# A transformer layer with differential attention, gated convolution and feed-forward

A Trainium2 kernel in Tile, and a series of changes to it. Each change is traced through the code, then its result is given.

The kernel runs one layer over 2048 sample rows and 128 prompt rows. It forms the conditioned scales and shifts from `cond` and `w_ada` alongside the q, k and v products for nine row groups, and spills the split halves to DRAM tiles. Attention follows for four heads, while the generator `filler` feeds TensorE with the gated convolution and the output projection through `pump`. The feed-forward part then runs in two chunks with accumulators in SBUF. Most operands of the large products are kept as an F32R part `h` and a residual `l`, and the framework derives all semaphore waits and slot releases from the order in which the code reads and writes each tile.

## The inputs

The reference program's inputs, by name, type and shape:

~~~text
x_prompt: float32 [1, 128, 1024]
x_sample: float32 [1, 2048, 1024]
cache_k: float32 [1, 1, 128, 4, 128]
cache_v: float32 [1, 1, 128, 4, 128]
c: float32 [1, 1024]
c_ctx: float32 [1024]
w_ada: float32 [1, 1024, 6144]
b_ada: float32 [1, 6144]
g_attn_pre: float32 [1, 1024]
g_attn_post: float32 [1, 1024]
g_ffn_pre: float32 [1, 1024]
g_ffn_post: float32 [1, 1024]
w_in: float32 [1, 1024, 3072]
conv_w: float32 [1, 3, 512]
conv_b: float32 [1, 512]
lambda_q1: float32 [1, 64]
lambda_k1: float32 [1, 64]
lambda_q2: float32 [1, 64]
lambda_k2: float32 [1, 64]
g_subln: float32 [1, 128]
w_out: float32 [1, 1024, 1024]
w_ffn_in: float32 [1, 1024, 5632]
w_ffn_out: float32 [1, 2816, 1024]
~~~

## The kernel

This version passes the check below.

~~~python
from contextlib import ExitStack
import concourse.bass as bass
import concourse.tile as tile
from concourse import mybir
from concourse.masks import make_identity
from concourse._compat import with_exitstack
F32 = mybir.dt.float32
F32R = mybir.dt.float32r
BF16 = mybir.dt.bfloat16
AF = mybir.ActivationFunctionType
ALU = mybir.AluOpType
AX = mybir.AxisListType
PSUM = bass.MemoryType.PSUM
DRAM = bass.MemoryType.DRAM
P = 128
D = 1024
KT = 8
NLAT = 2048
NT = 16
NALL = 2176
NH = 4
FF = 2816
NF = 22
EPS = 1e-6
SCALE = 0.125
ONE_MINUS_LI = 0.8
LI = 0.2
KC = ((0, 436), (436, 436), (872, 436), (1308, 436), (1744, 432))
SUB = 384
POOLW = 960
WLV = (2,)
LATER = "GGV"
RAWS, PER, FIRST = 6, 2, "VG"
RATE = (670, 1500)
CHUNK = ((0, 1, 2, 8, 3), (4, 5, 6, 7))
@with_exitstack
def layer(ctx, tc, x_prompt, x_sample, cache_k, cache_v, cond, w_ada, b_ada, gcol,
          w_qkv, w_bcx, convc, lams, g_subln, w_out, w_fi, w_fo, rope,
          y_prompt, y_sample, state_k, state_v):
    nc = tc.nc
    V, S, G, T = nc.vector, nc.scalar, nc.gpsimd, nc.tensor
    const = ctx.enter_context(tc.tile_pool(name="const", bufs=1))
    dram = ctx.enter_context(tc.tile_pool(name="dram", bufs=1, space=DRAM))
    ident = const.tile([P, P], F32, name="ident")
    make_identity(nc, ident)
    identr = const.tile([P, P], F32R, name="identr")
    V.tensor_copy(identr, ident)
    mhalf = const.tile([P, 2], F32, name="mhalf")
    V.memset(mhalf, -0.5)
    mone = const.tile([P, 2], F32, name="mone")
    V.memset(mone, -1.0)
    ud = [dram.tile([2, P, KT, 256], F32, name=f"ud{i}") for i in range(9)]
    kd = [dram.tile([NH, 2, P, w], F32, name=f"kd{w}") for w in (1792, 384)]
    kpd = dram.tile([NH, 2, P, P], F32, name="kpd")
    qd = [dram.tile([NH, 2, 64, 2, 256], F32, name=f"qd{i}") for i in range(9)]
    vd = dram.tile([18, P, NH, 256], F32, name="vd")
    mixh = [dram.tile([NH, 2, P, 256], F32, name=f"mixh{i}") for i in range(9)]
    mixc = dram.tile([4, 2, P, NALL], F32, name="mixc")
    x2d = [dram.tile([P, D], F32, name=f"x2d{i}") for i in range(17)]
    u2d = [dram.tile([2, P, KT, P], F32, name=f"u2d{i}") for i in range(8)]
    ggd = dram.tile([4, D], F32, name="ggd")
    def dma(out, in_):
        out, in_ = (x.bitcast(F32) if x.dtype == F32R else x for x in (out, in_))
        with tc.issue_after(behind[0]) if behind else ExitStack():
            return nc.sync.dma_start(out, in_).ins
    behind = []
    def split(h, l, src, eng=None):
        S.copy(h, src)
        (eng or V).tensor_tensor(l, src, h.bitcast(F32), op=ALU.subtract)
    def rsqrt_mean(pool, ss, n, width, name, eng=None):
        r = pool.tile([P, width], F32, tag=name, name=name, bufs=2)
        (eng or V).tensor_scalar(r, ss, 1.0 / n, EPS, op0=ALU.mult, op1=ALU.add)
        G.tensor_tensor(r, r, mhalf[:, :width], op=ALU.pow)
        return r
    gc = const.tile([P, 4, KT], F32, name="gc")
    dma(gc, gcol)
    modc = const.tile([P, 4, 2, KT], F32, name="modc")
    cw = const.tile([P, 4, 4], F32, name="cw")
    g08 = const.tile([P, P], F32, name="g08")
    neglam = const.tile([P, 1], F32, name="neglam")
    r2s = const.tile([P, 17], F32, name="r2s")
    def pool(name, **kw):
        st = ExitStack()
        return st, st.enter_context(tc.tile_pool(name=name, reuse_waits="tile", **{"bufs": 1, **kw}))
    x_wq, wp = pool("wqv", side="left")
    x_p1, p1 = pool("p1", side="left")
    x_wk, wk = pool("wk", side="right")
    x_cb, cbp = pool("cbp", side="right")
    x_ad, ad = pool("ad0", side="right")
    x_psu, psu = pool("psu", space=PSUM, bufs=2)
    x_psk, psk = pool("psk", space=PSUM, bufs=2)
    x_psq, psq = pool("psq", space=PSUM, bufs=4)
    cb = cbp.tile([P, 2, D], F32, name="cb")
    bc = p1.tile([P, 48], F32, name="bc")
    mc = p1.tile([P, 48, 2], F32, name="mc")
    gates = p1.tile([P, 2, 2, KT], F32, name="gates")
    def cond_load(c):
        dma(cb[:, c, :], cond[c].partition_broadcast(P))
        S.activation(cb[:, c, :], cb[:, c, :], AF.Silu)
    first = {}
    def ada_load(b):
        raw = ad.tile([P, D], F32, tag="raw", name="raw", bufs=RAWS if b < 16 else 4)
        first[b] = dma(raw, w_ada[b])
        return raw
    def ada_sum(b, raw, c, eng):
        if eng is V:
            junk = cbp.tile([P, D], BF16, tag="jv", name="jv")
            V.scalar_tensor_tensor(junk, raw, 1.0, cb[:, c, :], op0=ALU.mult, op1=ALU.mult,
                                   accum_out=mc[:, b, c:c + 1])
        else:
            prod = cbp.tile([P, D], F32, tag="prod", name="prod", bufs=1)
            G.tensor_tensor(prod, raw, cb[:, c, :], op=ALU.mult)
            S.activation(prod, prod, AF.Copy, accum_out=mc[:, b, c:c + 1])
    def ada_cols(i, kt, cs):
        b = 8 * i + 2 * kt
        V.tensor_scalar(modc[:, i + 1, cs, kt], mc[:, b, cs], bc[:, b:b + 1], None, op0=ALU.add)
        V.tensor_scalar(modc[:, i, cs, kt], mc[:, b + 1, cs], bc[:, b + 1:b + 2], 1.0, op0=ALU.add, op1=ALU.add)
        V.tensor_scalar(modc[:, i, cs, kt], modc[:, i, cs, kt], gc[:, i // 2, kt:kt + 1], None, op0=ALU.mult)
    def ada_first(kt):
        raws = [ada_load(2 * kt + j) for j in range(2)]
        with tc.high_priority(offset=400):
            for j in range(2):
                ada_sum(2 * kt + j, raws[j], 0, V)
            ada_cols(0, kt, slice(0, 1))
        if kt == 0:
            cond_load(1)
        for j in range(2):
            ada_sum(2 * kt + j, raws[j], 1, V if FIRST[j] == "V" else G)
        ada_cols(0, kt, slice(1, 2))
    def ada_later(b):
        raw = ada_load(b)
        ada_sum(b, raw, 0, V)
        ada_sum(b, raw, 1, V if LATER[b % len(LATER)] == "V" else G)
        if b < 32:
            if b % 2:
                ada_cols(2, (b - 16) // 2, slice(0, 2))
            return
        which, k = divmod(b - 32, KT)
        V.tensor_scalar(gates[:, which, :, k], mc[:, b, :], bc[:, b:b + 1], gc[:, 2 + which, k:k + 1],
                        op0=ALU.add, op1=ALU.mult)
        if b == 47:
            ps = psu.tile([P, 512], F32, tag="psu", name="gt")
            T.transpose(ps[:32, :P], gates.rearrange("p w c k -> p (w c k)"), ident)
            gt = p1.tile([32, P], F32, name="gt")
            S.copy(gt, ps[:32, :P])
            dma(ggd.rearrange("w (k n) -> (w k) n", n=P), gt)
    wh, wl = {}, {}
    def qkv_weights(kt, js):
        raw = ad.tile([P, 2, 512], F32, tag="rawq", name="rawq", bufs=3)
        dma(raw[:, :len(js)], w_qkv[kt][:, js[0]:js[-1] + 1])
        for n, j in enumerate(js):
            pw = wk if j == 1 else wp
            h = pw.tile([P, 512], F32R, name=f"wh{j}_{kt}")
            l = pw.tile([P, 512], F32R, name=f"wl{j}_{kt}")
            split(h, l, raw[:, n, :], V if j in WLV else G)
            wh[j, kt], wl[j, kt] = h, l
    def norm_rows(src):
        xt = p1.tile([P, D], F32, tag="xt", name="xt", bufs=4)
        dma(xt, src)
        junk = p1.tile([P, D], BF16, tag="junk", name="junk")
        ss = p1.tile([P, 1], F32, tag="ss", name="ss", bufs=2)
        S.activation(junk, xt, AF.Square, accum_out=ss)
        r = rsqrt_mean(p1, ss, D, 1, "rr")
        G.tensor_scalar(xt, xt, r, 1.0, op0=ALU.mult, op1=ALU.mult)
        return xt
    def group_rows(gi):
        if gi == 8:
            return [norm_rows(x_prompt)]
        return [norm_rows(x_sample[(2 * gi + i) * P:(2 * gi + i + 1) * P, :]) for i in range(2)]
    def u_part(xs, gi, kk, between=None):
        n, c = len(xs), int(gi == 8)
        w = n * P
        up = psu.tile([P, 512], F32, tag="psu", name="up")
        ut = p1.tile([P, 2, 256], F32, tag="ut", name="ut", bufs=2)
        h = p1.tile([P, 2, 256], F32R, tag="uh", name="uh", bufs=6)
        l = p1.tile([P, 2, 256], F32R, tag="ul", name="ul", bufs=6)
        for a in range(2):
            kt = 2 * kk + a
            for i in range(n):
                T.transpose(up[:, a * 256 + i * P:a * 256 + (i + 1) * P],
                            xs[i][:, kt * P:(kt + 1) * P], ident)
            V.tensor_scalar(ut[:, a, :w], up[:, a * 256:a * 256 + w],
                            modc[:, 0, c, kt:kt + 1], modc[:, 1, c, kt:kt + 1],
                            op0=ALU.mult, op1=ALU.add)
            if between:
                split(h[:, a, :w], l[:, a, :w], ut[:, a, :w])
                between(kt, h[:, a, :], l[:, a, :])
        if not between:
            split(h[:, :, :w], l[:, :, :w], ut[:, :, :w])
        dma(ud[gi][0, :, 2 * kk:2 * kk + 2, :w], h[:, :, :w])
        dma(ud[gi][1, :, 2 * kk:2 * kk + 2, :w], l[:, :, :w])
        return [(h[:, a, :], l[:, a, :]) for a in range(2)]
    def qkv_mm(pq, u, i, j, kt):
        sl = slice(i * P, (i + 1) * P)
        T.matmul(pq, u[kt][0][:, sl], wh[j, kt], start=(kt == 0), stop=False)
        T.matmul(pq, u[kt][0][:, sl], wl[j, kt], start=False, stop=False)
        T.matmul(pq, u[kt][1][:, sl], wh[j, kt], start=False, stop=(kt == 7))
    def stack(st_list, dst, flip):
        n = len(st_list)
        for a in range(4):
            tp = psk.tile([P, 512], F32, tag="psk", name="tp")
            tv = tp.rearrange("p (m t) -> p m t", m=2)
            for m in range(2):
                for i, st in enumerate(st_list):
                    T.transpose(tp.bitcast(F32R)[:, m * 256 + i * P:m * 256 + (i + 1) * P],
                                st[:, 2 * a + m, :], identr)
            o = p1b.tile([P, 2, 256], F32R, tag="sto", name="sto", bufs=2)
            if a % 2 == flip:
                S.copy(o[:, :, :n * P], tv[:, :, :n * P])
            else:
                V.tensor_copy(o[:, :, :n * P], tv[:, :, :n * P])
            dst(a, o, n * P)
    def heads_split(src):
        st = p1b.tile([P, 8, P], F32R, tag="st", name="st", bufs=3)
        sv = src.rearrange("p (m d) -> p m d", m=8)
        split(st[:, :, 0:64], st[:, :, 64:128], sv)
        return st
    def v_split(src, kt):
        vt = p1b.tile([P, NH, 256], F32R, tag="vt", name="vt")
        sv = src.rearrange("p (h d) -> p h d", h=NH)
        split(vt[:, :, 0:128], vt[:, :, 128:256], sv)
        dma(vd[kt], vt)
    def k_store(cols):
        def f(a, o, n):
            part, c0 = (kd[0], cols) if cols < 1792 else (kd[1], cols - 1792)
            dma(part[a, :, :, c0:c0 + n].rearrange("m p t -> p m t"), o[:, :, :n])
        return f
    def q_store(i):
        def f(a, o, n):
            for s in range(2):
                dma(qd[i][a, s, :, :, :n], o[s * 64:(s + 1) * 64, :, :n])
        return f
    def kp_store(a, o, n):
        dma(kpd[a].rearrange("m p t -> p m t"), o[:, :, :n])
    def rotated(pq, rt, i):
        t1 = p1b.tile([P, 512], F32, tag="t1", name="t1", bufs=2)
        t2 = p1b.tile([P, 512], F32, tag="t2", name="t2")
        cosb = rt[:, i, 0, :].unsqueeze(1).to_broadcast([P, 8, 64])
        V.tensor_tensor(t1.rearrange("p (m d) -> p m d", m=8),
                        pq.rearrange("p (m d) -> p m d", m=8), cosb, op=ALU.mult)
        t2v = t2.rearrange("p (m x f d) -> p f m x d", m=8, x=2, f=2)
        pqv = pq.rearrange("p (m x f d) -> p f m x d", m=8, x=2, f=2)
        sinv = rt[:, i, 1, :].rearrange("p (x f d) -> p f x d", x=2, f=2)
        for f in range(2):
            V.tensor_tensor(t2v[:, f], pqv[:, 1 - f],
                            sinv[:, f].unsqueeze(1).to_broadcast([P, 8, 2, 16]), op=ALU.mult)
        G.tensor_tensor(t1, t1, t2, op=ALU.add)
        return t1
    def qkv_out(pq, gi, i, j, rt, sts):
        if gi == 8 and j > 0:
            so = p1b.tile([P, 512], F32, tag="t1", name="so", bufs=2)
            V.tensor_copy(so, pq)
            dma(state_k if j == 1 else state_v, so)
        if j == 2:
            v_split(pq, 2 * gi + i if gi < 8 else 17)
        else:
            sts.append(heads_split(pq if gi == 8 else rotated(pq, rt, i)))
    def out_stack(gi, j, sts):
        if j == 0:
            stack(sts, q_store(gi), 0)
        elif j == 1:
            stack(sts, k_store(gi * 256) if gi < 8 else kp_store, 1)
    u = {0: {}}
    pq0 = {(i, 1): psk.tile([P, 512], F32, tag="psk", name="pq0") for i in range(2)}
    for i in range(2):
        pq0[i, 0] = psq.tile([P, 512], F32, tag="psq", name="pq0")
    cond_load(0)
    dma(bc, b_ada)
    ada_first(0)
    xs = group_rows(0)
    qkv_weights(0, (0, 1))
    def follow(kt, h, l):
        u[0][kt] = (h, l)
        if kt < 7:
            ada_first(kt + 1)
            qkv_weights(kt + 1, (0, 1))
        for (i, j), pq in pq0.items():
            qkv_mm(pq, u[0], i, j, kt)
    for kk in range(4):
        u_part(xs, 0, kk, follow)
    behind.append(first[13])
    for kt in range(KT):
        qkv_weights(kt, (2,))
    x_ad.close()
    x_ad, ad = pool("ad1", side="right")
    x_pb, p1b = pool("p1b", side="left")
    lt = ad.tile([P, 4, 64], F32, name="lt")
    dma(lt, lams.partition_broadcast(P))
    V.tensor_tensor(lt[:, 0:2, :], lt[:, 0:4:2, :], lt[:, 1:4:2, :], op=ALU.mult)
    ls = ad.tile([P, 2], F32, name="ls")
    V.tensor_reduce(ls, lt[:, 0:2, :], axis=AX.X, op=ALU.add)
    S.activation(ls, ls, AF.Exp)
    V.tensor_tensor(neglam, ls[:, 0:1], ls[:, 1:2], op=ALU.subtract)
    V.tensor_scalar(neglam, neglam, LI, -1.0, op0=ALU.add, op1=ALU.mult)
    dma(cw, convc)
    dma(g08, g_subln.partition_broadcast(P))
    V.tensor_scalar(g08, g08, ONE_MINUS_LI, None, op0=ALU.mult)
    V.tensor_scalar(ls[:, 0:1], neglam, 0.0, None, op0=ALU.mult)
    V.tensor_scalar(g08, g08, ls[:, 0:1], None, op0=ALU.add)
    def qkv_group(gi, mid):
        n = 1 if gi == 8 else 2
        rt = None
        if gi < 8:
            rt = p1.tile([P, 2, 2, 64], F32, tag="rt", name="rt", bufs=2)
            dma(rt, rope[gi])
        for j in (1, 0, 2):
            sts = []
            for i in range(n):
                if gi == 0 and j < 2:
                    pq = pq0[i, j]
                else:
                    pq = psq.tile([P, 512], F32, tag="psq", name="pq")
                    for kt in range(KT):
                        qkv_mm(pq, u[gi], i, j, kt)
                qkv_out(pq, gi, i, j, rt, sts)
            mid[j]()
            out_stack(gi, j, sts)
            if j == 1 and "k" in mid:
                mid["k"]()
    def cached():
        ck = p1b.tile([P, 512], F32, tag="t1", name="ck", bufs=2)
        dma(ck, cache_k)
        stack([heads_split(ck)], k_store(NLAT), 0)
        cv = p1b.tile([P, 512], F32, tag="t1", name="cv", bufs=2)
        dma(cv, cache_v)
        v_split(cv, 16)
    hb = {}
    def heads_begin():
        nonlocal x_pk, pk, x_fw, pfw
        x_wk.close()
        x_pk, pk = pool("pk", side="right")
        x_fw, pfw = pool("pfw", side="right")
        hb["q"] = load_q(0, 0, 256)
        hb["k"] = load_keys(0)
        bcx_weights(0)
    def load_q(h, i, w):
        qt = pk.tile([P, 2, 2, 256], F32R, tag="qt", name="qt", bufs=2)
        src = qd[i][h, :, :, :, :w].rearrange("s d m t -> d s m t")
        for s in range(2):
            for r in range(2):
                dma(qt[r * 64:(r + 1) * 64, s, :, :w], src[:, s])
        return qt
    def load_keys(h):
        km = []
        for m in range(2):
            kt_ = pk.tile([P, NALL], F32R, tag="km", name="km", bufs=3)
            dma(kt_[:, :1792], kd[0][h, m])
            dma(kt_[:, 1792:], kd[1][h, m])
            km.append(kt_)
        kp = pk.tile([P, 2, P], F32R, tag="kp", name="kp")
        dma(kp, kpd[h].rearrange("m p t -> p m t"))
        return km, kp
    wb = {}
    x_pk = pk = x_fw = pfw = None
    def bcx_weights(g):
        for m in (1, 2, 0):
            h = pfw.tile([P, KT, P], F32R, tag=f"bh{m}", name="bh")
            l = pfw.tile([P, KT, P], F32R, tag=f"bl{m}", name="bl")
            for kk in range(2):
                raw = pfw.tile([P, 4, P], F32, tag="braw", name="braw")
                dma(raw, w_bcx[g, :, m, 4 * kk:4 * kk + 4])
                split(h[:, 4 * kk:4 * kk + 4], l[:, 4 * kk:4 * kk + 4], raw)
            wb[m] = (h, l)
    order = [0, 1, 2, 8, 3, 4, 5, 6, 7]
    ada_work = list(range(16, 48))
    rows = {}
    for n, gi in enumerate(order):
        nxt = order[n + 1] if n < 8 else None
        def rows_step():
            if nxt is not None:
                rows[nxt] = group_rows(nxt)
            for b in ada_work[:PER]:
                ada_later(b)
            del ada_work[:PER]
        def part_step(a):
            if nxt is not None:
                u.setdefault(nxt, [])
                for kk in (0, 1) if a == 0 else (2, 3):
                    u[nxt] += u_part(rows[nxt], nxt, kk)
            for b in ada_work[:PER]:
                ada_later(b)
            del ada_work[:PER]
        steps = {1: rows_step, 0: lambda: part_step(0), 2: lambda: part_step(1)}
        if nxt is None:
            steps["k"] = heads_begin
        qkv_group(gi, steps)
        behind.clear()
        if n == 0:
            cached()
        if n == 6:
            x_ad.close()
            x_cb.close()
    for x in (x_psq, x_psk, x_psu, x_pb, x_p1, x_wq):
        x.close()
    x_pa, pa = pool("pa", side="left")
    x_fu, pf = pool("pfu", side="right")
    x_pss, pss = pool("pss", space=PSUM, bufs=3, side="left")
    x_pst, pst = pool("pst", space=PSUM, bufs=2, side="right")
    x_psf, psf = pool("psf", space=PSUM, side="right", bufs=2)
    x_pso, pso = pool("pso", space=PSUM, side="right")
    ecount = [0]
    def e_tile():
        ecount[0] += 1
        if x_fu is not None and ecount[0] % 6 == 0:
            return pf.tile([P, NALL], F32, tag="e", name="e")
        return pa.tile([P, NALL], F32, tag="e", name="e", bufs=5)
    def softmaxes(qt, nq, km, kcs):
        nk = sum(n for _, n in kcs)
        sm = pa.tile([P, 2, 2], F32, tag="sm", name="sm", bufs=3)
        r = pa.tile([P, 2, 2], F32, tag="r", name="r", bufs=3)
        out = []
        for t in range(nq):
            e = []
            for m in range(2):
                et = e_tile()
                mx = pa.tile([P, 5], F32, tag="mx", name="mx", bufs=4)
                for ci, (k0, n) in enumerate(kcs):
                    ps = pss.tile([P, 512], F32, tag="s", name="s")
                    for s in range(2):
                        mm = T.matmul(ps[:, :n], qt[:, s, m, t * P:(t + 1) * P], km[m][:, k0:k0 + n],
                                      start=(s == 0), stop=(s == 1))
                        marks.append(mm.ins)
                    V.tensor_scalar(et[:, k0:k0 + n], ps[:, :n], SCALE, None, op0=ALU.mult, op1=ALU.max,
                                    accum_out=mx[:, ci:ci + 1])
                    pump()
                nm = pa.tile([P, 1], F32, tag="nm", name="nm", bufs=4)
                V.tensor_reduce(nm, mx[:, :len(kcs)], axis=AX.X, op=ALU.max, negate=True)
                S.activation(et[:, :nk], et[:, :nk], AF.Exp, bias=nm, scale=1.0, accum_out=sm[:, t, m:m + 1])
                e.append(et)
            V.reciprocal(r[:, t, :], sm[:, t, :])
            wt = pa.tile([P, 1], F32, tag="wt", name="wt", bufs=3)
            V.tensor_scalar(wt, r[:, t, 1:2], neglam, sm[:, t, 0:1], op0=ALU.mult, op1=ALU.mult)
            V.tensor_scalar(wt, wt, 1e30, -1e30, op0=ALU.min, op1=ALU.max)
            cut = nk - (POOLW if nk > 128 else 0)
            if cut < nk:
                G.tensor_scalar(e[1][:, cut:nk], e[1][:, cut:nk], wt, 1.0, op0=ALU.mult, op1=ALU.mult)
                G.tensor_tensor(e[0][:, cut:nk], e[0][:, cut:nk], e[1][:, cut:nk], op=ALU.add)
            V.scalar_tensor_tensor(e[0][:, :cut], e[1][:, :cut], wt, e[0][:, :cut],
                                   op0=ALU.mult, op1=ALU.add)
            out.append(e[0])
        return out, r
    def values(h, i, ar, vts, nkt):
        a, r0 = ar
        nq = len(a)
        w = nq * P
        o = pso.tile([P, 256], F32, tag="o", name="o")
        todo = []
        def products(k0, nn, ah, al):
            for j in range(nn):
                k = k0 + j
                vh, vl = vts[k][:, 0:128], vts[k][:, 128:256]
                T.matmul(o[:, :w], vh, ah[:, j, :w], start=(k == 0), stop=False)
                T.matmul(o[:, :w], vl, ah[:, j, :w], start=False, stop=False)
                T.matmul(o[:, :w], vh, al[:, j, :w], start=False, stop=(k == nkt - 1))
        for k0 in range(0, nkt, 2):
            nn = min(2, nkt - k0)
            tp = pst.tile([P, 2, 256], F32, tag="t", name="t")
            for j in range(nn):
                for t in range(nq):
                    T.transpose(tp[:, j, t * P:(t + 1) * P], a[t][:, (k0 + j) * P:(k0 + j + 1) * P], ident)
            ah = pa.tile([P, 2, 256], F32R, tag="ath", name="ath", bufs=3)
            al = pa.tile([P, 2, 256], F32R, tag="atl", name="atl", bufs=3)
            split(ah[:, :nn, :w], al[:, :nn, :w], tp[:, :nn, :w])
            todo.append((k0, nn, ah, al))
            if k0 in (2, 8) and post:
                post.pop(0)()
            if len(todo) > 2:
                products(*todo.pop(0))
            pump()
        while todo:
            products(*todo.pop(0))
        while post:
            post.pop(0)()
        ot = pa.tile([P, 256], F32, tag="ot", name="ot", bufs=2)
        S.copy(ot[:, :w], o[:, :w])
        oc = pa.tile([P, 2, 2, P], F32R, tag="oc", name="oc", bufs=2)
        def normed():
            tq = pst.tile([P, 2, 256], F32, tag="t", name="tq")
            for t in range(nq):
                T.transpose(tq[:, 0, t * P:(t + 1) * P], ot[:, t * P:(t + 1) * P], ident)
            on = pa.tile([P, 2, P], F32, tag="on", name="on", bufs=2)
            S.copy(on[:, :nq], tq[:, 0, :w].rearrange("p (t d) -> p t d", t=nq))
            ss = pa.tile([P, 2], F32, tag="oss", name="oss", bufs=2)
            junk = pa.tile([P, P], F32, tag="ojunk", name="ojunk")
            for t in range(nq):
                S.activation(junk, on[:, t, :], AF.Square, scale=r0[:, t, 0:1], accum_out=ss[:, t:t + 1])
            rr = rsqrt_mean(pa, ss[:, :nq], P, nq, "orr", G)
            G.tensor_tensor(rr, rr, r0[:, :nq, 0], op=ALU.mult)
            for t in range(nq):
                V.scalar_tensor_tensor(on[:, t, :], on[:, t, :], rr[:, t:t + 1], g08,
                                       op0=ALU.mult, op1=ALU.mult)
            split(oc[:, 0, :nq], oc[:, 1, :nq], on[:, :nq])
        def stored():
            tm = pst.tile([P, 2, 256], F32, tag="t", name="tm")
            for s in range(2):
                for t in range(nq):
                    T.transpose(tm.bitcast(F32R)[:, s, t * P:(t + 1) * P], oc[:, s, t, :], identr)
            mt = pa.tile([P, 2, 256], F32R, tag="mt", name="mt")
            S.copy(mt[:, :, :w], tm[:, :, :w])
            dma(mixh[i][h, :, :, :w].rearrange("s p t -> p s t"), mt[:, :, :w])
        post.extend([normed, stored])
    carry = {}
    def bcx_load(ci):
        uts = []
        w = 256 if ci < 7 else 384
        for kk in range(4):
            parts = [pf.tile([P, 2, 384], F32R, tag=f"fu{s}", name="fu", bufs=5) for s in range(2)]
            for s, x in enumerate(parts):
                dma(x[:, :, :256], ud[ci][s, :, 2 * kk:2 * kk + 2, :])
                if ci == 7:
                    dma(x[:, :, 256:], ud[8][s, :, 2 * kk:2 * kk + 2, :P])
            uts += [[x[:, a, :w] for x in parts] for a in range(2)]
        return uts
    def bcx(g, ci, uts):
        w = 256 if ci < 7 else 384
        segs = [(ci, 0, 256)] + [(8, 256, P)] * (ci == 7)
        def gemm(out, m):
            h, l = wb[m]
            for kt in range(KT):
                if kt and kt % 2 == 0:
                    yield 6 * w
                T.matmul(out, h[:, kt, :], uts[kt][0], start=(kt == 0), stop=False)
                T.matmul(out, h[:, kt, :], uts[kt][1], start=False, stop=False)
                T.matmul(out, l[:, kt, :], uts[kt][0], start=False, stop=(kt == 7))
        def bank(name):
            return psf.tile([P, 2, 256], F32, tag="f", name=name).rearrange("p a t -> p (a t)")
        pc = bank("fc")
        px = pc[:, 256:] if ci < 7 else bank("fx")
        yield from gemm(pc[:, :w], 1)
        yield 6 * w
        yield from gemm(px[:, :w], 2)
        cs_ = pf.tile([P, 384], F32, tag="cs", name="cs_")
        S.copy(cs_[:, :w], pc[:, :w])
        zs = []
        for tok, c0, n in segs:
            z = pf.tile([P, 260], F32, tag="z", name="z", bufs=3)
            if tok in (0, 8):
                G.memset(z[:, 0:2], 0.0)
            else:
                G.tensor_copy(z[:, 0:2], carry["z"][:, 256:258])
            V.tensor_tensor(z[:, 2:2 + n], cs_[:, c0:c0 + n], px[:, c0:c0 + n], op=ALU.mult)
            if tok >= 7:
                G.memset(z[:, 2 + n:3 + n], 0.0)
            zs.append(z)
        carry["z"] = zs[0]
        pb_ = bank("fb")
        yield 6 * w
        yield from gemm(pb_[:, :w], 0)
        bts = []
        for tok, c0, n in segs:
            bt = pf.tile([P, 260], F32, tag="bt", name="bt", bufs=3)
            if tok in (0, 8):
                G.memset(bt[:, 0:1], 0.0)
            else:
                G.tensor_copy(bt[:, 0:1], carry["b"][:, 256:257])
            S.copy(bt[:, 1:1 + n], pb_[:, c0:c0 + n])
            bts.append(bt)
        carry["b"] = bts[0]
        for (tok, c0, n), z, bt in zip(segs, zs, bts):
            n += tok >= 7
            y = pf.tile([P, 260], F32, tag="y", name="y")
            y2 = pf.tile([P, 260], F32, tag="y2", name="y2")
            G.tensor_scalar(y[:, :n], z[:, 0:n], cw[:, g, 0:1], cw[:, g, 3:4], op0=ALU.mult, op1=ALU.add)
            for k in (1, 2):
                G.tensor_scalar(y2[:, :n], z[:, k:k + n], cw[:, g, k:k + 1], 1.0, op0=ALU.mult, op1=ALU.mult)
                G.tensor_tensor(y[:, :n], y[:, :n], y2[:, :n], op=ALU.add)
            G.tensor_tensor(y[:, :n], y[:, :n], bt[:, :n], op=ALU.mult)
            mo = pf.tile([P, 2, 260], F32R, tag="mo", name="mo")
            split(mo[:, 0, :n], mo[:, 1, :n], y[:, :n], G)
            a = int(tok in (0, 8))
            t0 = tok * 256 - 1
            dma(mixc[g, :, :, t0 + a:t0 + n].rearrange("s p t -> p s t"), mo[:, :, a:n])
        yield 6 * w
    def load_values(h):
        vts = []
        for k in range(18):
            vt = pa.tile([P, 256], F32R, tag="vv", name="vv", bufs=19)
            dma(vt, vd[k, :, h, :])
            vts.append(vt)
        return vts
    def t4(name):
        return prow.tile([P, D], F32, tag="t4", name=name, bufs=4)
    woh, wol = [], []
    def out_weights():
        for kt in range(KT):
            raw = t4("wr")
            dma(raw, w_out[kt * P:(kt + 1) * P, :])
            h = po.tile([P, D], F32R, name=f"woh{kt}")
            l = po.tile([P, D], F32R, name=f"wol{kt}")
            split(h, l, raw)
            woh.append(h)
            wol.append(l)
    gg = None
    proj = [(gi, i) for gi in order for i in range(1 if gi == 8 else 2)]
    def projected(idx, bank):
        nonlocal gg
        gi, i = proj[idx]
        lat = gi < 8
        ti = 2 * gi + i
        if idx == 0 or gi == 8 or proj[idx - 1][0] == 8:
            gg = prow.tile([P, D], F32, tag="gg", name="gg")
            dma(gg, ggd[0 if lat else 1].partition_broadcast(P))
        xr, tt = t4("xr"), t4("tt")
        dma(xr, x_sample[ti * P:(ti + 1) * P, :] if lat else x_prompt)
        mx = pk.tile([P, NALL], F32R, tag="km", name="mixt", bufs=3)[:, :2048].rearrange("p (k t) -> p k t", t=P)
        c0 = ti * P if lat else NLAT
        dma(mx[:, 0:8], mixh[gi][:, :, :, i * P:(i + 1) * P].rearrange("k s p t -> p (k s) t"))
        dma(mx[:, 8:16], mixc[:, :, :, c0:c0 + P].rearrange("k s p t -> p (k s) t"))
        ss = const.tile([P, 2], F32, tag="ss", name="ss", bufs=2)
        for b in range(2):
            bs = slice(b * 512, (b + 1) * 512)
            ps = bank()
            for kt in range(KT):
                if kt:
                    yield 3 * 512
                T.matmul(ps, mx[:, 2 * kt, :], woh[kt][:, bs], start=(kt == 0), stop=False)
                T.matmul(ps, mx[:, 2 * kt, :], wol[kt][:, bs], start=False, stop=False)
                T.matmul(ps, mx[:, 2 * kt + 1, :], woh[kt][:, bs], start=False, stop=(kt == 7))
            S.copy(tt[:, bs], ps)
            S.activation(ps, ps, AF.Square, scale=1.0 / 32, accum_out=ss[:, b:b + 1])
            if b == 0:
                yield 3 * 512
        r = const.tile([P, 1], F32, tag="rr", name="rr", bufs=2)
        V.tensor_scalar(r, ss[:, 0:1], ss[:, 1:2], EPS, op0=ALU.add, op1=ALU.add)
        G.tensor_tensor(r, r, mhalf[:, :1], op=ALU.pow)
        V.scalar_tensor_tensor(tt, tt, r, gg, op0=ALU.mult, op1=ALU.mult)
        V.tensor_tensor(tt, tt, xr, op=ALU.add)
        dma(x2d[ti], tt)
        ss2 = const.tile([P, 1], F32, tag="ss2", name="ss2", bufs=2)
        S.activation(xr, tt, AF.Square, scale=1.0 / 32, accum_out=ss2)
        V.tensor_scalar(ss2, ss2, EPS, None, op0=ALU.add)
        G.tensor_tensor(r2s[:, ti:ti + 1], ss2, mhalf[:, :1], op=ALU.pow)
        yield 3 * 512
    def psf_bank():
        return psf.tile([P, 2, 256], F32, tag="f", name="psx").rearrange("p a t -> p (a t)")
    def late_bank():
        nb[0] += 1
        if nb[0] % 3 < 2:
            return psf_bank()
        return pso.tile([P, 512], F32, tag="o", name="psx")
    def filler():
        nonlocal done, x_fu, x_pr, prow, x_wo, po
        fill = [(g, ci) for g in range(4) for ci in range(8)]
        uts = bcx_load(0)
        for k, (g, ci) in enumerate(fill):
            if ci == 0 and g > 0:
                bcx_weights(g)
            nxt = bcx_load(fill[k + 1][1]) if k < 31 else None
            yield from bcx(g, ci, uts)
            uts = nxt
        x_fu.close()
        x_fw.close()
        x_fu = None
        x_pr, prow = pool("prow", side="right")
        x_wo, po = pool("pwo", side="right")
        out_weights()
        while done < 17:
            while order.index(proj[done][0]) >= ready:
                yield 0
            yield from projected(done, psf_bank if ready < 9 else late_bank)
            done += 1
    x_pr = prow = x_wo = po = None
    nb = [0]
    done = ready = 0
    credit = 0.0
    todo = filler()
    def pump():
        nonlocal credit
        credit += RATE[x_fu is None]
        while credit > 0:
            with tc.issue_after(marks[-1]) if marks else ExitStack():
                c = next(todo)
            if not c:
                credit = 0.0
                break
            credit -= c
    work = [(h, i) for h in range(NH) for i in order]
    pending = None
    post = []
    marks = []
    for n, (h, i) in enumerate(work):
        if i == 0:
            qt = hb.pop("q") if n == 0 else load_q(h, 0, 256)
            km, kp = hb.pop("k") if n == 0 else load_keys(h)
            vts = load_values(h)
        lat = i < 8
        if i > 0:
            qt = load_q(h, i, 256 if lat else 128)
        if lat:
            ar = softmaxes(qt, 2, km, KC)
        else:
            ar = softmaxes(qt, 1, [kp[:, 0, :], kp[:, 1, :]], ((0, 128),))
        if pending:
            values(*pending)
        pending = (h, i, ar, vts if lat else vts[17:], 17 if lat else 1)
        ready = max(0, n - 28)
    values(*pending)
    while post:
        post.pop(0)()
    ready = 9
    x_pa.close()
    x_pu, pu = pool("pu", side="left")
    x_ex, extra = pool("extra", side="left")
    u2 = {}
    chunks = [[t_ for gi in gs for t_ in ((16,) if gi == 8 else (2 * gi, 2 * gi + 1))] for gs in CHUNK]
    def u2_tiles():
        for si in range(3):
            for s in range(2):
                u2[s, si] = pu.tile([P, KT, SUB], F32R, tag=f"u2{s}{si}", name=f"u2{s}{si}")
    def build(ti, row, bank, ut_tile, out):
        c = int(ti == 16)
        dma(row, x2d[ti])
        G.tensor_scalar(row, row, r2s[:, ti:ti + 1], 1.0, op0=ALU.mult, op1=ALU.mult)
        for kk in range(2):
            up = bank().rearrange("p (a t) -> p a t", t=P)
            ut = ut_tile().rearrange("p (a t) -> p a t", t=P)
            for a in range(4):
                kt = 4 * kk + a
                T.transpose(up[:, a, :], row[:, kt * P:(kt + 1) * P], ident)
                V.tensor_scalar(ut[:, a, :], up[:, a, :], modc[:, 2, c, kt:kt + 1], modc[:, 3, c, kt:kt + 1],
                                op0=ALU.mult, op1=ALU.add)
            out(kk, ut)
    def pst_bank():
        return pst.tile([P, 2, 256], F32, tag="t", name="up2").rearrange("p a t -> p (a t)")
    def build_kept(j):
        si, off = (j * P) // SUB, (j * P) % SUB
        def out(kk, ut):
            h, l = (u2[s, si][:, 4 * kk:4 * kk + 4, off:off + P] for s in range(2))
            split(h, l, ut)
        build(chunks[0][j], extra.tile([P, D], F32, tag="row", name="row", bufs=2), pst_bank,
              lambda: extra.tile([P, 512], F32, tag="t2", name="ut2", bufs=2), out)
    u2_tiles()
    j = 0
    start, last = done, -1
    for _ in todo:
        while j * (17 - start) < 9 * (done - start) and j < 9:
            build_kept(j)
            j += 1
    while j < 9:
        build_kept(j)
        j += 1
    def wi_tiles(src):
        raw = t4("raw4")
        dma(raw, src)
        hl = pk.tile([P, NALL], F32R, tag="km", name="wi", bufs=3)
        h, l = hl[:, :D], hl[:, D:2 * D]
        split(h, l, raw)
        return h, l
    wi0 = [wi_tiles(w_fi[0, :, m]) for m in range(2)]
    x_wo.close()
    x_ex.close()
    x_pss.close()
    for x in (x_pso, x_psf, x_pst):
        x.close()
    x_pw, pwb = pool("pwb", side="left")
    x_ac, pb = pool("pb", side="right")
    x_psg, psg = pool("psg", space=PSUM, side="left", bufs=2)
    x_psy, psy = pool("psy", space=PSUM, side="right", bufs=2)
    ggf = prow.tile([P, D], F32, tag="gg", name="ggf")
    dma(ggf, ggd[2].partition_broadcast(P))
    wo = {}
    nwo = [0]
    def t2(name):
        return pwb.tile([P, 512], F32, tag="t2", name=name, bufs=2)
    def build_spilled(j):
        def out(kk, ut):
            h, l = t2("u2h").bitcast(F32R).rearrange("p (a t) -> p a t", t=P), ut.bitcast(F32R)
            S.copy(h, ut)
            V.tensor_tensor(l, ut, h.bitcast(F32), op=ALU.subtract)
            dma(u2d[j][0, :, 4 * kk:4 * kk + 4], h)
            dma(u2d[j][1, :, 4 * kk:4 * kk + 4], l)
        build(chunks[1][j], pwb.tile([P, D], F32, tag="x2", name="row", bufs=1),
              lambda: psg.tile([P, 512], F32, tag="gu"[j % 2], name="up2"), lambda: t2("ut2"), out)
    def wo_tiles(f):
        raw = t4("rawo")
        dma(raw, w_fo[f * P:(f + 1) * P, :])
        for b in range(2):
            nwo[0] += 1
            hl = (pk if nwo[0] % 2 else pwb).tile([P, 2, 512], F32R, tag="qt", name="wo", bufs=2)
            h, l = hl[:, 0], hl[:, 1]
            split(h, l, raw[:, b * 512:(b + 1) * 512])
            wo[f, b] = (h, l)
    for ch in range(2):
        tiles = chunks[ch]
        ntok = len(tiles) * P
        subs = [(s, min(SUB, ntok - s)) for s in range(0, ntok, SUB)]
        acc = [pb.tile([P, D], F32, tag=f"acc{i}", name=f"acc{i}") for i in range(len(tiles))]
        hid = {}
        def up_unit(f, wg, wu, si):
            s0, n = subs[si]
            pss_ = []
            for tag, (h, l) in (("g", wg), ("u", wu)):
                ps = psg.tile([P, 512], F32, tag=tag, name="psg")
                for kt in range(KT):
                    hs = h[:, kt * P:(kt + 1) * P]
                    ls_ = l[:, kt * P:(kt + 1) * P]
                    uh, ul = u2[0, si][:, kt, :n], u2[1, si][:, kt, :n]
                    T.matmul(ps[:, :n], hs, uh, start=(kt == 0), stop=False)
                    T.matmul(ps[:, :n], hs, ul, start=False, stop=False)
                    T.matmul(ps[:, :n], ls_, uh, start=False, stop=(kt == 7))
                pss_.append(ps)
            sg = t2("sg")
            S.activation(sg[:, :n], pss_[0][:, :n], AF.Silu)
            V.tensor_tensor(sg[:, :n], sg[:, :n], pss_[1][:, :n], op=ALU.mult)
            hh = pb.tile([P, SUB], F32R, tag="hh", name="hh", bufs=8)
            hl = pb.tile([P, SUB], F32R, tag="hl", name="hl", bufs=8)
            split(hh[:, :n], hl[:, :n], sg[:, :n])
            hid[f, si] = (hh, hl)
        def down_unit(f0, i, first, last):
            si, off = (i * P) // SUB, (i * P) % SUB
            ps = psy.tile([P, 2, 512], F32, tag="y", name="psy")
            for fi, f in enumerate((f0, f0 + 1)):
                hh, hl = (t_[:, off:off + P] for t_ in hid[f, si])
                for b in range(2):
                    woh_, wol_ = wo[f, b]
                    T.matmul(ps[:, b, :], hh, woh_, start=(fi == 0), stop=False)
                    T.matmul(ps[:, b, :], hh, wol_, start=False, stop=False)
                    T.matmul(ps[:, b, :], hl, woh_, start=False, stop=(fi == 1))
            pf_ = ps.rearrange("p b w -> p (b w)")
            a = acc[i]
            if first:
                V.tensor_copy(a, pf_)
            elif not last:
                V.tensor_tensor(a, pf_, a, op=ALU.add)
            else:
                end = ch == 1 and i == len(tiles) - 1
                cuts = [slice(0, 512), slice(512, D)] if end else [slice(0, D)]
                ti = tiles[i]
                x2 = t4("x2") if i % 3 else pwb.tile([P, D], F32, tag="x2", name="x2", bufs=1)
                dma(x2, x2d[ti])
                gg = ggf
                if ti == 16:
                    gg = t4("gg8")
                    dma(gg, ggd[3].partition_broadcast(P))
                ss = const.tile([P, 2], F32, tag="ss", name="ss", bufs=2)
                for n, c in enumerate(cuts):
                    V.tensor_tensor(a[:, c], pf_[:, c], a[:, c], op=ALU.add)
                    S.activation(pf_[:, c], a[:, c], AF.Square, scale=1.0 / 32, accum_out=ss[:, n:n + 1])
                r = const.tile([P, 1], F32, tag="rr", name="rr", bufs=2)
                V.tensor_scalar(r, ss[:, 0:1], ss[:, 1:2] if end else 0.0, EPS, op0=ALU.add, op1=ALU.add)
                G.tensor_tensor(r, r, mhalf[:, :1], op=ALU.pow)
                y = y_prompt if ti == 16 else y_sample[ti * P:(ti + 1) * P, :]
                for c in cuts:
                    V.scalar_tensor_tensor(a[:, c], a[:, c], r, gg[:, c], op0=ALU.mult, op1=ALU.mult)
                    (V if ch and i > 4 else G).tensor_tensor(a[:, c], a[:, c], x2[:, c], op=ALU.add)
                    dma(y[:, c], a[:, c])
        downs = []
        for f in range(NF):
            wg, wu = wi0 if f == 0 else [wi_tiles(w_fi[f, :, m]) for m in range(2)]
            wo_tiles(f)
            final = f == NF - 1
            if f % 2 == 1:
                nxt = [(f - 1, i, f == 1, final) for i in range(len(tiles))]
            for si in range(len(subs)):
                up_unit(f, wg, wu, si)
                if f % 2 == 0 and si == 0:
                    for d in downs:
                        down_unit(*d)
                if final and ch == 0 and si == len(subs) - 1:
                    wi0 = [wi_tiles(w_fi[0, :, m]) for m in range(2)]
                if final and si == 1:
                    for d in nxt[:5]:
                        down_unit(*d)
            if ch == 0 and f % 2 and 0 <= f // 2 - 1 < 8:
                build_spilled(f // 2 - 1)
            if f % 2 == 1:
                downs = nxt
        downs = downs[5:]
        if ch == 0:
            u2_tiles()
            for j in range(8):
                si, off = (j * P) // SUB, (j * P) % SUB
                for s in range(2):
                    dma(u2[s, si][:, :, off:off + P], u2d[j][s])
        for d in downs:
            down_unit(*d)
    for x in (x_psg, x_psy, x_ac, x_pw, x_pu, x_pr, x_pk):
        x.close()
def kernel(**inputs):
    import numpy as np
    import concourse.bacc as bacc
    from concourse.bass_utils import run_bass_kernel_spmd
    a = {k: np.asarray(v) for k, v in inputs.items()}
    w_in = a["w_in"][0]
    half = 16
    t = np.arange(NLAT)
    inv = (1.0 / (np.float32(10000.0) ** (np.arange(half, dtype=np.float32) / np.float32(half)))).astype(np.float32)
    ar = (t // 64).astype(np.float32)[:, None] * inv[None, :]
    ac = (t % 64).astype(np.float32)[:, None] * inv[None, :]
    cos = np.concatenate([np.cos(ar), np.cos(ar), np.cos(ac), np.cos(ac)], axis=1)
    sin = np.concatenate([-np.sin(ar), np.sin(ar), -np.sin(ac), np.sin(ac)], axis=1)
    rope = np.stack([cos, sin], axis=1).astype(np.float32)
    rope = np.ascontiguousarray(rope.reshape(8, 2, P, 2, 64).transpose(0, 2, 1, 3, 4))
    def cols(v, n):
        return v.reshape(n, P).T
    def blocks(w):
        m = w.reshape(w.shape[0], 6, KT, P)
        order = [(3 * f + j, k) for f in range(2) for k in range(KT) for j in range(2)]
        order += [(3 * f + 2, k) for f in range(2) for k in range(KT)]
        return np.stack([m[:, j, k].T for j, k in order])
    arrays = {
        "x_prompt": a["x_prompt"][0],
        "x_sample": a["x_sample"][0],
        "cache_k": a["cache_k"].reshape(P, 512),
        "cache_v": a["cache_v"].reshape(P, 512),
        "cond": np.stack([a["c"][0], a["c_ctx"]]),
        "w_ada": blocks(a["w_ada"][0]),
        "b_ada": blocks(a["b_ada"])[:, :, 0].T,
        "gcol": np.stack([cols(a[k][0], KT) for k in ("g_attn_pre", "g_ffn_pre", "g_attn_post", "g_ffn_post")], axis=1),
        "w_qkv": w_in[:, :1536].reshape(KT, P, 3, 512),
        "w_bcx": w_in[:, 1536:].reshape(KT, P, 3, 4, P).transpose(3, 1, 2, 0, 4),
        "convc": np.concatenate([a["conv_w"][0], a["conv_b"]], axis=0).reshape(4, 4, P).transpose(2, 1, 0),
        "lams": np.stack([a["lambda_q1"][0], a["lambda_k1"][0], a["lambda_q2"][0], a["lambda_k2"][0]]),
        "g_subln": a["g_subln"][0],
        "w_out": a["w_out"][0],
        "w_fi": a["w_ffn_in"][0].reshape(KT, P, 2, NF, P).transpose(3, 1, 2, 0, 4).reshape(NF, P, 2, KT * P),
        "w_fo": a["w_ffn_out"][0],
        "rope": rope,
    }
    arrays = {f"in_{k}": np.ascontiguousarray(v) for k, v in arrays.items()}
    outs = {
        "y_prompt": (P, D), "y_sample": (NLAT, D), "state_k": (P, 512), "state_v": (P, 512),
    }
    nc = bacc.Bacc("TRN2", target_bir_lowering=False, num_devices=1)
    args = [nc.dram_tensor(k, v.shape, mybir.dt.from_np(v.dtype), kind="ExternalInput").ap() for k, v in arrays.items()]
    args += [nc.dram_tensor(f"out_{k}", s, F32, kind="ExternalOutput").ap() for k, s in outs.items()]
    with tile.TileContext(nc, schedule_with_timeline_sim=True) as tc:
        layer(tc, *args)
    r = run_bass_kernel_spmd(nc, [arrays], core_ids=[0]).results[0]
    return (
        r["out_y_prompt"].reshape(1, P, D),
        r["out_y_sample"].reshape(1, NLAT, D),
        r["out_state_k"].reshape(1, 1, P, NH, P),
        r["out_state_v"].reshape(1, 1, P, NH, P),
    )
~~~

## The check

Each version is built for the chip and then run in the instruction-level simulator with its race detector on. The run must end, and the outputs must be finite and agree with the reference within bounds. A version can fail by a data race (a PSUM bank conflict among them), a semaphore race, a deadlock, NaN or inf, wrong values, a read of memory that it has not written, or a refusal by the build. The simulator fills memory that was never written with NaN and refuses most reads of bytes that still belong to an earlier tile. Tile gives a tile its slot at its first write; tiles of one tag take their slots in the order in which the code first writes them, while other ready work may be reordered; a deadlock over slots is found when the kernel is built.

## Change 1, to the kernel above

~~~diff
--- before.py
+++ after.py
@@ -67,6 +67,9 @@
     def split(h, l, src, eng=None):
         S.copy(h, src)
         (eng or V).tensor_tensor(l, src, h.bitcast(F32), op=ALU.subtract)
+    def split_scaled(h, l, src, scale):
+        S.activation(h, src, AF.Copy, scale=scale)
+        V.scalar_tensor_tensor(l, src, scale, h.bitcast(F32), op0=ALU.mult, op1=ALU.subtract)
     def rsqrt_mean(pool, ss, n, width, name, eng=None):
         r = pool.tile([P, width], F32, tag=name, name=name, bufs=2)
         (eng or V).tensor_scalar(r, ss, 1.0 / n, EPS, op0=ALU.mult, op1=ALU.add)
@@ -76,7 +79,7 @@
     dma(gc, gcol)
     modc = const.tile([P, 4, 2, KT], F32, name="modc")
     cw = const.tile([P, 4, 4], F32, name="cw")
-    g08 = const.tile([P, P], F32, name="g08")
+    g08 = const.tile([P, 1], F32, name="g08")
     neglam = const.tile([P, 1], F32, name="neglam")
     r2s = const.tile([P, 17], F32, name="r2s")
     def pool(name, **kw):
@@ -293,7 +296,7 @@
     V.tensor_tensor(neglam, ls[:, 0:1], ls[:, 1:2], op=ALU.subtract)
     V.tensor_scalar(neglam, neglam, LI, -1.0, op0=ALU.add, op1=ALU.mult)
     dma(cw, convc)
-    dma(g08, g_subln.partition_broadcast(P))
+    dma(g08, g_subln)
     V.tensor_scalar(g08, g08, ONE_MINUS_LI, None, op0=ALU.mult)
     V.tensor_scalar(ls[:, 0:1], neglam, 0.0, None, op0=ALU.mult)
     V.tensor_scalar(g08, g08, ls[:, 0:1], None, op0=ALU.add)
@@ -487,9 +490,7 @@
             rr = rsqrt_mean(pa, ss[:, :nq], P, nq, "orr", G)
             G.tensor_tensor(rr, rr, r0[:, :nq, 0], op=ALU.mult)
             for t in range(nq):
-                V.scalar_tensor_tensor(on[:, t, :], on[:, t, :], rr[:, t:t + 1], g08,
-                                       op0=ALU.mult, op1=ALU.mult)
-            split(oc[:, 0, :nq], oc[:, 1, :nq], on[:, :nq])
+                split_scaled(oc[:, 0, t], oc[:, 1, t], on[:, t, :], rr[:, t:t + 1])
         def stored():
             tm = pst.tile([P, 2, 256], F32, tag="t", name="tm")
             for s in range(2):
@@ -587,7 +588,10 @@
             dma(raw, w_out[kt * P:(kt + 1) * P, :])
             h = po.tile([P, D], F32R, name=f"woh{kt}")
             l = po.tile([P, D], F32R, name=f"wol{kt}")
-            split(h, l, raw)
+            if kt < NH:
+                split_scaled(h, l, raw, g08)
+            else:
+                split(h, l, raw)
             woh.append(h)
             wol.append(l)
     gg = None
@@ -911,7 +915,7 @@
         "w_bcx": w_in[:, 1536:].reshape(KT, P, 3, 4, P).transpose(3, 1, 2, 0, 4),
         "convc": np.concatenate([a["conv_w"][0], a["conv_b"]], axis=0).reshape(4, 4, P).transpose(2, 1, 0),
         "lams": np.stack([a["lambda_q1"][0], a["lambda_k1"][0], a["lambda_q2"][0], a["lambda_k2"][0]]),
-        "g_subln": a["g_subln"][0],
+        "g_subln": a["g_subln"][0][:, None],
         "w_out": a["w_out"][0],
         "w_fi": a["w_ffn_in"][0].reshape(KT, P, 2, NF, P).transpose(3, 1, 2, 0, 4).reshape(NF, P, 2, KT * P),
         "w_fo": a["w_ffn_out"][0],
~~~

The change moves the `g08` factor from the rows in `normed` to the first `NH` row blocks of `w_out`, and applies `rr` and `g08` through a new `split_scaled`. Two things are to be checked: whether `h` and `l` in `split_scaled` sum to `src` times `scale`, and whether `g08[p]` belongs to the channel on partition p of every `w_out` block that `projected` multiplies with `mixh`.

`S.activation(h, src, AF.Copy, scale=scale)` writes the product as F32R. By the Trainium skill's page "ScalarE: Activation LUTs", an ACTIVATE applies its scale, immediate or per partition, before the function. `V.scalar_tensor_tensor` forms `src` times `scale` again and subtracts the stored `h`, read through `h.bitcast(F32)`; that read puts VectorE behind ScalarE. So `l` is the product minus `h`, and the pair sums to the scaled value. In `normed` the partitions of `on` are tokens, and `rr[:, t:t + 1]` holds one scale per token.

`stored` transposes `oc[:, s, t, :]`, so partition p of `mixh` is channel p of a head. `projected` loads `mx[:, 0:8]` from it; planes 2*kt and 2*kt + 1, for kt below 4, meet `woh[kt]` and `wol[kt]`, whose partition p is row kt*128 + p of `w_out`. `g08` is now a [128, 1] column of 0.8 times `g_subln`, one vector for all four heads. Blocks 4 to 7 meet `mixc` and take plain `split`. The factor enters exactly once, on the right rows.

Verdict: it passes the check.

Result: the version passed the check.

## Change 2, to the kernel above

~~~diff
--- before.py
+++ after.py
@@ -152,7 +152,7 @@
             pw = wk if j == 1 else wp
             h = pw.tile([P, 512], F32R, name=f"wh{j}_{kt}")
             l = pw.tile([P, 512], F32R, name=f"wl{j}_{kt}")
-            split(h, l, raw[:, n, :], V if j in WLV else G)
+            split(h, l, raw[:, n, :], G)
             wh[j, kt], wl[j, kt] = h, l
     def norm_rows(src):
         xt = p1.tile([P, D], F32, tag="xt", name="xt", bufs=4)
~~~

The change has `qkv_weights` compute the residual `l` of every weight block on GpSimd, where the blocks with `j` equal to 2 used VectorE before. Two things are to be checked: whether every operand of that subtraction lies in SBUF, where GpSimd can reach it, and whether the last reads of `rawq` tiles finish before the memory of `ad0` is reused after `x_ad.close()`.

`raw` comes from `ad`, and `h` and `l` come from `wk` or `wp`; none of these pools is opened with `space=PSUM`. The three operands of the subtraction are therefore [128, 512] pieces of SBUF. The Trainium skill's page "PSUM — Partial Sum Buffer" shuts GpSimd out of PSUM, where none of these operands lies, so it can run all 24 subtractions. In the `(2,)` calls the DMA fills `raw[:, :1]`, and only `raw[:, 0, :]` is read, so no unwritten byte is touched.

`rawq` has three slots, and the last loop over `KT` fills eight tiles. Each tile has three accessors: the DMA, `S.copy` and the GpSimd subtraction. Its release depends on all three, whichever engine runs the last. A DMA into a reused slot waits for that release, and so does the first write of `ad1` that lands on the same bytes after `x_ad.close()`.

Each subtraction waits only for a DMA and a copy that stand earlier in the code, so no circle of waits arises. `qkv_mm` reads `wl[2, kt]` behind its GpSimd writer.

Verdict: it passes the check.

Result: the version passed the check.

## Change 3, on top of change 1

~~~diff
--- before.py
+++ after.py
@@ -588,10 +588,7 @@
             dma(raw, w_out[kt * P:(kt + 1) * P, :])
             h = po.tile([P, D], F32R, name=f"woh{kt}")
             l = po.tile([P, D], F32R, name=f"wol{kt}")
-            if kt < NH:
-                split_scaled(h, l, raw, g08)
-            else:
-                split(h, l, raw)
+            split(h, l, raw)
             woh.append(h)
             wol.append(l)
     gg = None
~~~

The change makes `out_weights` split all eight row blocks of `w_out` with plain `split`, without `g08`. Two things are to be checked: whether each `raw` tile of tag `t4` is held until both instructions of `split` have read it, and whether the factor in `g08` is applied once to the head outputs somewhere between `normed` and the matmuls of `projected`.

`t4` has four slots and `out_weights` draws eight `raw` tiles from it. Each is written by one DMA and read by `S.copy` and by the VectorE subtraction inside `split`. A slot passes to a later tile only when both readers are done, so every `woh` and `wol` block is the faithful split of its rows.

In the version it starts from, `normed` applies only `rr[:, t:t + 1]` through `split_scaled`, and `stored` copies that to `mixh` unchanged. Now `g08` is loaded, multiplied by 0.8 and added to, but no instruction consumes it afterwards: neither `normed`, nor `out_weights`, nor the matmuls of `projected`.

The products for kt 0 to 3 therefore lack 0.8 times `g_subln[p]` on each channel, while kt 4 to 7, from `mixc`, are unchanged. The normalisation by `r` in `projected` rescales the whole row and cannot restore the ratio of the two parts. The error passes through `x2d` into both `y_prompt` and `y_sample`. `state_k` and `state_v` leave in `qkv_out`, ahead of all this, and stay right.

Verdict: it gives wrong values.

Result: the version gave wrong values.

~~~text
output 0 (1, 128, 1024): relative error 1.493e-01 (under 2e-2 is asked for); farthest at (0, 26, 763): 4.206889629364014 for 2.6277403831481934
output 1 (1, 2048, 1024): relative error 1.381e-01 (under 2e-2 is asked for); farthest at (0, 1884, 651): -2.296879529953003 for -4.002107620239258
output 2 (1, 1, 128, 4, 128): relative error 5.116e-07 (under 2e-2 is asked for); farthest at (0, 0, 39, 1, 121): -4.077800750732422 for -4.077805042266846
output 3 (1, 1, 128, 4, 128): relative error 5.094e-07 (under 2e-2 is asked for); farthest at (0, 0, 65, 0, 125): 2.2064661979675293 for 2.2064707279205322
~~~

## Change 4, on top of change 2

~~~diff
--- before.py
+++ after.py
@@ -122,15 +122,13 @@
             for j in range(2):
                 ada_sum(2 * kt + j, raws[j], 0, V)
             ada_cols(0, kt, slice(0, 1))
-        if kt == 0:
-            cond_load(1)
         for j in range(2):
             ada_sum(2 * kt + j, raws[j], 1, V if FIRST[j] == "V" else G)
         ada_cols(0, kt, slice(1, 2))
     def ada_later(b):
         raw = ada_load(b)
         ada_sum(b, raw, 0, V)
-        ada_sum(b, raw, 1, V if LATER[b % len(LATER)] == "V" else G)
+        ada_sum(b, raw, 1, G)
         if b < 32:
             if b % 2:
                 ada_cols(2, (b - 16) // 2, slice(0, 2))
~~~

The change removes the call `cond_load(1)` from `ada_first` and makes `ada_later` take the sum for `c` equal to 1 through the GpSimd branch for every block. Two things are to be checked: whether `cb[:, 1, :]` is written before `ada_sum` reads it, and whether the single slot of `prod` is free of its earlier reader each time the GpSimd branch writes it.

`cb` is one [128, 2, 1024] tile, and its only writer is `cond_load(c)`, whose DMA and Silu fill `cb[:, c, :]`. The single call left is `cond_load(0)`, so half 0 is written and half 1 has no writer anywhere.

`ada_first(0)` still calls `ada_sum(2 * kt + j, raws[j], 1, ...)`. With `FIRST` equal to "VG", block 0 goes to `V.scalar_tensor_tensor` and block 1 to `G.tensor_tensor`; both take `cb[:, c, :]` with c equal to 1. No write exists for these reads to wait on, so nothing holds them back on account of `cb`, and they fetch 1024 elements per partition of `cb` that nothing filled. On a chip the same read would bring in leftover bytes, which would reach `mc[:, b, 1:2]` and the prompt's modulation.

`prod` has one slot. GpSimd writes it, and the in-place `S.activation` is its only other accessor, so the next GpSimd write waits for that ScalarE instruction. All 40 uses, 8 in `ada_first` and 32 in `ada_later`, are ordered in this way. The unwritten half of `cb` is what stops the kernel.

Verdict: it reads memory that it has not written, or goes out of bounds.

Result: the version read memory that it had not written, or went out of bounds.

~~~text
RuntimeError: Attempt to read data for sbuf tensor cb_160 (id: 16) accessed memory that's uninitialized
~~~

## Change 5, to the kernel above

~~~diff
--- before.py
+++ after.py
@@ -130,7 +130,7 @@
     def ada_later(b):
         raw = ada_load(b)
         ada_sum(b, raw, 0, V)
-        ada_sum(b, raw, 1, V if LATER[b % len(LATER)] == "V" else G)
+        ada_sum(b, raw, 1, G)
         if b < 32:
             if b % 2:
                 ada_cols(2, (b - 16) // 2, slice(0, 2))
~~~

The change makes `ada_later` take the sum for `c` equal to 1 through the GpSimd branch of `ada_sum` for every block, instead of alternating by `LATER`. Two things are to be checked: whether the single slot of `prod` is released by ScalarE before GpSimd writes the next product, and whether `mc[:, b, 1:2]` is complete before `ada_cols` or the `gates` computation reads it.

`prod` is allocated with `bufs=1`. Its accessors are `G.tensor_tensor`, which writes it, and `S.activation(prod, prod, AF.Copy, ...)`, which reads and rewrites it. The release depends on both, so the GpSimd product of the next block waits for the ScalarE sum of the one before, while that sum waits only for its own product. The chain runs forward through 32 later blocks, of which 21 took this branch under "GGV", and cannot close on itself.

`accum_out=mc[:, b, c:c + 1]` makes ScalarE the writer of the column for c equal to 1. `ada_cols(2, (b - 16) // 2, slice(0, 2))` runs only for odd `b` and reads columns b - 1 and b, both written earlier in the code; the `gates` line reads `mc[:, b, :]` after both calls of `ada_sum`. VectorE therefore waits for ScalarE on each read.

`raw` keeps its slot until VectorE and GpSimd have read it. Six blocks per group use up the 32 during n equal to 5, ahead of `x_cb.close()` at n equal to 6.

Verdict: it passes the check.

Result: the version passed the check.
